# A change to a kernel

A Trainium2 kernel in raw Bass. Each change is traced through the code before it is run; then its result is given, and at the end why.

## The inputs

From the reference program:

~~~python
D_MODEL = 1024
BATCH = 1
SEQ = 1024
DEPTH = 1
N_Q_HEADS = 8
N_KV_HEADS = 2
HEAD_DIM = 64
GQA_GROUP = N_Q_HEADS // N_KV_HEADS
ATTN_WIDTH = N_Q_HEADS * HEAD_DIM
KV_WIDTH = N_KV_HEADS * HEAD_DIM
WINDOW = 128
BLOCK = 128
N_BUCKETS = 32
MAX_DISTANCE = 128
POOL_WINDOWS = (2, 4, 8, 16)
N_POOL_GROUPS = len(POOL_WINDOWS)
POOL_WIDTH = D_MODEL // 2
POOL_GROUP_DIM = POOL_WIDTH // N_POOL_GROUPS
MIX_WIDTH = ATTN_WIDTH + POOL_WIDTH
IN_WIDTH = ATTN_WIDTH + 2 * KV_WIDTH + POOL_WIDTH
D_FF = 2816
MACARON_WEIGHT = 0.5
PLE_DIM = 256
EPS = 1e-6
NEG_INF = -1e30
kernel_name = "hybrid_swa_sink_pool_macaron_ple"
_drawn_inputs = setup_inputs
def setup_inputs(seed: int = 0) -> dict:
    key = jax.random.key(seed)
    ks = jax.random.split(key, 24)
    f32 = jnp.float32
    def nrm(k, shape, scale):
        return jax.random.normal(k, shape, f32) * scale
    def gain(k, shape):
        return 1.0 + 0.05 * jax.random.normal(k, shape, f32)
    L = DEPTH
    return {
        "x": nrm(ks[0], (BATCH, SEQ, D_MODEL), 1.0),
        "p": nrm(ks[1], (DEPTH, BATCH, SEQ, PLE_DIM), 1.0),
        "ffn1_norm": gain(ks[2], (L, D_MODEL)),
        "ffn1_w_gu": nrm(ks[3], (L, D_MODEL, 2 * D_FF), D_MODEL ** -0.5),
        "ffn1_w_down": nrm(ks[4], (L, D_FF, D_MODEL), D_FF ** -0.5),
        "mix_norm": gain(ks[5], (L, D_MODEL)),
        "w_in": nrm(ks[6], (L, D_MODEL, IN_WIDTH), D_MODEL ** -0.5),
        "q_norm": gain(ks[7], (L, HEAD_DIM)),
        "k_norm": gain(ks[8], (L, HEAD_DIM)),
        "rel_bias": nrm(ks[9], (N_BUCKETS, N_Q_HEADS), 0.5),
        "sinks": nrm(ks[10], (L, N_Q_HEADS), 1.0),
        "pool_w": nrm(ks[11], (L, N_POOL_GROUPS, POOL_GROUP_DIM, POOL_GROUP_DIM), POOL_GROUP_DIM ** -0.5),
        "pool_scale": gain(ks[12], (L, POOL_WIDTH)),
        "w_out": nrm(ks[13], (L, MIX_WIDTH, D_MODEL), MIX_WIDTH ** -0.5),
        "ffn2_norm": gain(ks[14], (L, D_MODEL)),
        "ffn2_w_gu": nrm(ks[15], (L, D_MODEL, 2 * D_FF), D_MODEL ** -0.5),
        "ffn2_w_down": nrm(ks[16], (L, D_FF, D_MODEL), D_FF ** -0.5),
        "ple_norm": gain(ks[17], (L, D_MODEL)),
        "ple_w_gate": nrm(ks[18], (L, D_MODEL, D_MODEL), D_MODEL ** -0.5),
        "ple_b_gate": nrm(ks[19], (L, D_MODEL), 0.02),
        "ple_w_proj": nrm(ks[20], (L, PLE_DIM, D_MODEL), PLE_DIM ** -0.5),
        "ple_post_norm": gain(ks[21], (L, D_MODEL)),
    }
def setup_inputs(seed=0):
    import zlib
    import numpy as np
    out = dict(_drawn_inputs(seed))
    spreads = {}
    factors = {'ffn1_norm': 2.8,
     'q_norm': 8.0,
     'k_norm': 8.0,
     'sinks': 178.351,
     'ffn2_norm': 3.611,
     'ple_norm': 25.298,
     'ple_b_gate': 62.304,
     'ple_post_norm': 9.432,
     'rel_bias': 3.211,
     'pool_scale': 4.248}
    for name, (base, spread) in spreads.items():
        noise = np.random.default_rng([zlib.crc32(name.encode()), seed]).standard_normal(out[name].shape)
        drawn = base * np.exp(spread * noise) if base else spread * noise
        out[name] = __import__('jax').numpy.asarray(drawn.astype(out[name].dtype))
    for name, factor in factors.items():
        out[name] = (out[name] * factor).astype(out[name].dtype)
    return out
~~~

## The kernel

This version passes the check below. Parts that the changes do not touch are left out, as marked.

~~~python
import math
from contextlib import ExitStack
import numpy as np
import concourse.bass as bass
from concourse import mybir
F32 = mybir.dt.float32
F32R = mybir.dt.float32r
ACT = mybir.ActivationFunctionType
ALU = mybir.AluOpType
P = 128
D_MODEL = 1024
SEQ = 1024
N_Q_HEADS = 8
N_KV_HEADS = 2
HEAD_DIM = 64
ATTN_WIDTH = N_Q_HEADS * HEAD_DIM
KV_WIDTH = N_KV_HEADS * HEAD_DIM
N_BUCKETS = 32
MAX_DISTANCE = 128
WINDOW = 128
POOL_WINDOWS = (2, 4, 8, 16)
POOL_WIDTH = D_MODEL // 2
D_FF = 2816
PLE_DIM = 256
MACARON_WEIGHT = 0.5
EPS = 1e-6
NEG_INF = -1e30
KT = D_MODEL // P
PT_TILES = PLE_DIM // P
HALF = SEQ // 2
NB = SEQ // P
HB = NB // 2
HPK = N_Q_HEADS // N_KV_HEADS
NG = len(POOL_WINDOWS)
HALO = max(POOL_WINDOWS)
FT = D_FF // P
GF = 2
GROUPS = FT // GF
UNIT = KT * P
SKEW = 3 * P
C_G = {"ffn1": 0, "mix": 8, "ffn2": 16, "ple": 24, "post": 32}
C_BGATE, C_PSCALE, C_QN, C_KN, C_SINK, C_EPS, C_EPSQ = 40, 48, 52, 53, 54, 62, 63
N_SMALL = 64
C_GAIN = [C_G["ffn1"], C_G["mix"], C_G["ffn2"], C_G["ple"]]
K_ID, K_ONES, K_BLK, K_RC = 0, P, 2 * P, 3 * P
N_CONST = K_RC + NG * HALO
W_PROJ, W_FFN1 = 0, 2
FFN_UNITS = 3 * FT
W_IN = W_FFN1 + FFN_UNITS
N_IN = 10
W_OUT = W_IN + N_IN
W_FFN2 = W_OUT + KT
W_GATE = W_FFN2 + FFN_UNITS
N_UNITS = W_GATE + KT
NRAW = 2
N_MIXU = 2 * N_IN + 2 * KT
S_PROJ, S_POOLW = 0, 2
S_FFN1 = S_POOLW + 1
S_MIX = S_FFN1 + FFN_UNITS
S_FFN2 = S_MIX + N_MIXU
S_GATE = S_FFN2 + FFN_UNITS
LAG = 5
MIX_SLOTS = 2 * GF
DN_SLOT = 2 * GF
GU = 2 * FT
RES_FFN = 2 * KT * GROUPS
RES_MIX = 2 * KT
COL_Q, COL_K, COL_V, COL_U = 0, 4, 5, 6
def mix_plan():
    def win(a, what, i=0):
        return ("win", a, what, i)
    plan = [win(0, "k"), ("norm", 3), win(0, "v"), ("qks", 0, "k", 0), win(0, "q", 0), ("vt", 0)]
    order = [win(0, "q", t) for t in range(1, HPK)] + [win(0, "u", g) for g in range(NG)] + [win(1, "k")]
    for j, step in enumerate(order):
        plan.append(step)
        if j < HPK:
            plan.append(("qks", 0, "q", j))
        plan += [("tile", 3, k) for k in range(2 * j, 2 * j + 2) if k <= KT]
    fill = [win(1, "v")] + [win(1, "q", t) for t in range(HPK)] + [win(1, "u", g) for g in range(NG - 1)]
    ready = {0: [("qks", 1, "k", 0)], 1: [("vt", 1)], 2: [("qks", 1, "q", 0)], 3: [("qks", 1, "q", 1)],
             4: [("qks", 1, "q", 2)], 5: [("qks", 1, "q", 3)]}
    for u in range(NB):
        plan.append(("scores", u))
        plan += ready.get(u, [])
        if u < NG:
            plan.append(("prep", 0, u))
        plan.append(fill[u])
        if u:
            plan.append(("pv", u - 1))
        plan.append(("probs", u))
        if 1 <= u <= NG:
            plan.append(("pool", 0, u - 1))
    plan += [win(1, "u", NG - 1), ("pv", NB - 1)]
    for u in range(NB, 2 * NB):
        plan.append(("scores", u))
        if u - NB < NG:
            plan.append(("prep", 1, u - NB))
        plan.append(("wout", 0, u - NB))
        if u > NB:
            plan.append(("pv", u - 1))
        plan.append(("probs", u))
        if 1 <= u - NB <= NG:
            plan.append(("pool", 1, u - NB - 1))
    plan += [("norm", 4), ("pv", 2 * NB - 1)]
    for d in range(KT):
        plan.append(("wout", 1, d))
# ... lines 107 to 109 left out
PLAN = mix_plan()
WIN_ORDER = [[(s[2], s[3]) for s in PLAN if s[0] == "win" and s[1] == a] for a in (0, 1)]
assert all(len(x) == N_IN for x in WIN_ORDER)
def dram_unit(what, i):
    return W_IN + {"q": COL_Q, "k": COL_K, "v": COL_V, "u": COL_U}[what] + i
MAIN = [("proj", a, d) for a in (0, 1) for d in range(KT)]
MAIN += [s for s in PLAN if s[0] in ("win", "pool", "wout")]
MAIN += [("gate", a, d) for a in (0, 1) for d in range(KT)]
MAIN_AT = {s: n for n, s in enumerate(MAIN)}
MIXU = [s for s in PLAN if s[0] in ("win", "wout")]
MIXU_AT = {s: m for m, s in enumerate(MIXU)}
assert len(MIXU) == N_MIXU and N_MIXU % MIX_SLOTS == 0
N_GATE0 = MAIN_AT[("gate", 0, 0)]
def unit_of(step):
    return dram_unit(step[2], step[3]) if step[0] == "win" else W_OUT + step[2]
# ... lines 125 to 141 left out
FREED = freed_table()
# ... lines 143 to 145 left out
QKS = [s for s in PLAN if s[0] == "qks"]
QKS_AT = {s[1:]: i for i, s in enumerate(QKS)}
POOLS = [(a, g) for a in (0, 1) for g in range(NG)]
def program(nc, xT, pT, units, poolw, small, const, onehot, rel, band, e_dram, out):
    with ExitStack() as ctx:
        cursor = [-(-nc.sbuf_base // 64) * 64]
        def place(name, shape, dt=F32, at=None):
            size = 4 * int(np.prod(shape[1:]))
            where = cursor[0] if at is None else at
            if at is None:
                cursor[0] += -(-size // 32) * 32
            return nc.alloc_sbuf_tensor_at(name, list(shape), dt, offset=where), where
# ... lines 158 to 181 left out
        const_sb, _ = place("const_sb", (P, N_CONST))
# ... lines 183 to 188 left out
        d_hi, _ = place("d_hi", (P, HALF), F32R)
        d_lo, _ = place("d_lo", (P, HALF), F32R)
# ... lines 191 to 195 left out
        UB = HALO + HALF
        ub, _ = place("ub", (P, NG, UB), at=dn_at)
        win_a, _ = place("win_a", (P, UB), at=dn_at + 4 * NG * UB)
        win_b, _ = place("win_b", (P, UB), at=dn_at + 4 * (NG + 1) * UB)
# ... lines 200 to 215 left out
        NEGM, SM, ES, DEN, RCP, MX = range(6)
        def col(c):
            return small_sb[:, c:c + 1]
        def tok(a):
            return slice(a * HALF, (a + 1) * HALF)
        def plain(ap):
            return ap.bitcast(F32)
        bank = [ctx.enter_context(nc.psum_tensor(f"bank{i}", [P, 512], F32)) for i in range(8)]
# ... lines 224 to 226 left out
        def sem(name):
            return ctx.enter_context(nc.semaphore(name))
# ... lines 229 to 243 left out
        main_made, main_copied, sig_made = sem("main_made"), sem("main_copied"), sem("sig_made")
        gate_made, up_made, silu_made, product_made = sem("gate_made"), sem("up_made"), sem("silu_made"), sem("product_made")
        act_rounded, act_split = sem("act_rounded"), sem("act_split")
        down_made, res_added = sem("down_made"), sem("res_added")
# ... lines 248 to 252 left out
        pool_in, pool_rounded, pool_split = sem("pool_in"), sem("pool_rounded"), sem("pool_split")
        scores_made, scores_biased, max_made, exp_made = sem("scores_made"), sem("scores_biased"), sem("max_made"), sem("exp_made")
        probs_normed, probs_turned, probsT_copied = sem("probs_normed"), sem("probs_turned"), sem("probsT_copied")
        pv_made, attn_rounded, attn_split = sem("pv_made"), sem("attn_rounded"), sem("attn_split")
        dve_step = sem("dve_step")
        y_made, y_out = sem("y_made"), sem("y_out")
        freed_sem = {"esq": e_square, "act": main_copied, "lo": pool_split, "res": res_added, "sig": sig_made}
        assert FREED[MAIN_AT[PLAN[0]]][1] == 1
        def copied(step):
            kind, value = FREED[MAIN_AT[step]]
            assert kind == "act"
            return value
        def h_count(nrm, k):
            return KT * nrm + k + 1
        def sq_count(nrm, k):
            return KT * nrm + k + 1
        def acc_count(nrm, k):
            return (KT - 1) * nrm + k
        block = ctx.enter_context(nc.Block())
        def store(sp, n):
            a, d = n // KT, n % KT
            sp.wait_ge(y_made, n + 1)
            sp.dma_start(out[d * P:(d + 1) * P, tok(a)], x_sb[:, d, tok(a)]).then_inc(y_out, 16)
        @block.sync
        def _(sp):
            def load(n, src, size=UNIT):
                if n >= NRAW:
                    sp.wait_ge(unit_split, n - NRAW + 1)
                sp.dma_start(raw[n % NRAW][:, 0:size], src).then_inc(raw_in[n % NRAW], 16)
# ... lines 282 to 317 left out
            ffn_loads(W_FFN2, S_FFN2, [W_GATE + j for j in range(MIX_SLOTS)])
            sp.wait_ge(down_made, 2 * RES_FFN)
            sp.dma_start(e_sb[1][:, :, :], e_dram[1, :, 0:KT, :]).then_inc(e_in[1], 16)
            for m in range(MIX_SLOTS, 2 * KT):
# ... lines 322 to 328 left out
        def _(pool):
            def split(raw_tile, hi, lo, rounded):
                pool.tensor_scalar(hi, raw_tile, 1.0, 1.0, ALU.mult, ALU.mult).then_inc(unit_hi, 1)
                pool.wait_ge(unit_hi, rounded)
                pool.tensor_tensor(lo, raw_tile, plain(hi), ALU.subtract).then_inc(unit_split, 1)
            def unit(n, hi, lo, size=UNIT):
                pool.wait_ge(raw_in[n % NRAW], 16 * (n // NRAW + 1))
                split(raw[n % NRAW][:, 0:size], hi, lo, n + 1)
            def slot_unit(n, s):
                unit(n, w_hi[s][:, :], w_lo[s][:, :])
            def ffn_units(ph, s0):
                per = 3 * GF
                with pool.Fori(0, GROUPS - 1) as g:
                    for j in range(per):
                        n = s0 + 2 * GF + j
                        if j < GF:
                            s, used, count = DN_SLOT + j, gate_made, g * (2 * GF) + (ph * GU + 1)
                        else:
                            s = j - GF
                            used, count = up_made, g * (2 * GF) + (ph * GU + GF + s // 2 + 1)
                        pool.wait_ge(used, count)
                        pool.wait_ge(raw_in[n % NRAW], g * (16 * per // NRAW) + 16 * (n // NRAW + 1))
                        pool.tensor_tensor(tick[:, :], zero[:, :], zero[:, :], ALU.add)
                        split(raw[n % NRAW][:, :], w_hi[s][:, :], w_lo[s][:, :], g * per + (n + 1))
                pool.wait_ge(gate_made, (ph + 1) * GU - 2 * GF + 1)
                for j in range(GF):
                    slot_unit(s0 + FFN_UNITS - GF + j, DN_SLOT + j)
                for s in range(MIX_SLOTS):
                    if s == 2:
                        a = acc[1][:, :]
                        for k in range(1, KT):
                            pool.wait_ge(square_made, sq_count(4 * ph + 3, k))
                            if k >= 2:
                                pool.wait_ge(squares_added, acc_count(4 * ph + 3, k - 1))
                            pool.tensor_tensor(a, a, sq[k % 2][:, :], ALU.add).then_inc(squares_added, 1)
                    pool.wait_ge(up_made, (ph + 1) * GU - GF + s // 2 + 1)
                    slot_unit(s0 + FFN_UNITS + s, s)
            pool.memset(zero[:, :], 0.0).then_inc(zero_made, 1)
# ... lines 367 to 372 left out
            for k in range(1, KT):
                pool.wait_ge(e_square, KT + k + 1)
                if k >= 2:
                    pool.wait_ge(e_added[1], k - 1)
                pool.tensor_tensor(eacc[1][:, :], eacc[1][:, :], esq[k % 4][:, :], ALU.add).then_inc(e_added[1], 1)
            pool.wait_ge(main_made, 2 * KT)
            ffn_units(0, S_FFN1)
            for m in range(MIX_SLOTS, N_MIXU):
                pool.wait_ge(main_made, MAIN_AT[MIXU[m - MIX_SLOTS]] + 1)
                slot_unit(S_MIX + m, m % MIX_SLOTS)
            for s in range(MIX_SLOTS):
                pool.wait_ge(main_made, MAIN_AT[MIXU[N_MIXU - MIX_SLOTS + s]] + 1)
                slot_unit(S_FFN2 + s, s)
            pool.wait_ge(pool_in, 2 * NG)
            pool.wait_ge(v_turned, 2)
            ffn_units(1, S_FFN2)
            for m in range(MIX_SLOTS, 2 * KT):
                pool.wait_ge(main_made, N_GATE0 + m - MIX_SLOTS + 1)
                slot_unit(S_GATE + m, m % MIX_SLOTS)
        @block.tensor
        def _(pe):
            def three(ps, whi, wlo, vhi, vlo, first, last):
                pe.matmul(ps, whi, vhi, start=first, stop=False)
                pe.matmul(ps, whi, vlo, start=False, stop=False)
                return pe.matmul(ps, wlo, vhi, start=False, stop=last)
            def wait_sum_bank(use):
                i = BANK7_AT[use]
                if i:
                    kind, *which = BANK7[i - 1]
                    done = {"e": e_std, "norm": std_made, "qks": qk_std, "vt": v_copied}[kind]
                    pe.wait_ge(done, (QKS_AT[tuple(which)] if kind == "qks" else which[0]) + 1)
            def wait_main_bank(n):
                if n >= 2:
                    kind, value = FREED[n - 2]
                    pe.wait_ge(freed_sem[kind], value)
            def norm_sum(nrm):
                pe.wait_ge(squares_added, acc_count(nrm, KT - 1))
                wait_sum_bank(("norm", nrm))
                pe.matmul(sum_bank[:, :], ones, acc[nrm % 2][:, :], start=True, stop=True).then_inc(sum_made, 1)
            def e_sums(a):
                pe.wait_ge(e_added[a], KT - 1)
                wait_sum_bank(("e", a))
                pe.matmul(sum_bank[:, :], ones, eacc[a][:, :], start=True, stop=True).then_inc(e_sum, 1)
            def eight(ps, s, a, nrm=None, order=range(KT), ahead=None):
                for k in order:
                    if nrm is not None:
                        pe.wait_ge(h_split, h_count(nrm, k))
                    if ahead and k == 0:
                        ahead()
                    c = slice(k * P, (k + 1) * P)
                    last = three(ps[:, :], w_hi[s][:, c], w_lo[s][:, c], h_hi[:, k, tok(a)], h_lo[:, k, tok(a)],
                                 k == order[0], k == order[-1])
                return last
            def ffn(ph, s0):
                per = 3 * GF
                def gate_up(g, i, nrm=None, between=None):
                    a, f = i // GF, i % GF
                    if nrm is None:
                        pe.wait_ge(h_split, h_count(4 * ph + a, KT - 1))
                    if i >= 2:
                        pe.wait_ge(product_made, g * (2 * GF) + (ph * GU + i - 1))
                    pe.wait_ge(unit_split, g * per + (s0 + 2 * f + 1))
                    eight(gate_bank[i % 2], 2 * f, a, nrm).then_inc(gate_made, 1)
                    if between:
                        between()
                    pe.wait_ge(unit_split, g * per + (s0 + 2 * f + 2))
                    eight(up_bank[i % 2], 2 * f + 1, a).then_inc(up_made, 1)
                def down_tiles(g, a, tiles, fs):
                    for d in tiles:
                        r = a * KT + d
                        if r >= 3 and fs[0] == 0:
                            pe.wait_ge(res_added, g * (2 * KT) + (ph * (RES_FFN + RES_MIX) + r - 2))
                        c = slice(d * P, (d + 1) * P)
                        for f in fs:
                            last = three(down_bank[r % 3][:, :], w_hi[DN_SLOT + f][:, c], w_lo[DN_SLOT + f][:, c],
                                         act_hi[:, f, tok(a)], act_lo[:, f, tok(a)], f == 0, f == GF - 1)
                        if fs[-1] == GF - 1:
                            last.then_inc(down_made, 1)
                def down(g, a):
                    pe.wait_ge(act_split, g * (2 * GF) + (ph * GU + GF * (a + 1)))
                    pe.wait_ge(unit_split, g * per + (s0 + per))
                    down_tiles(g, a, range(KT), range(GF))
                if ph == 0:
                    pe.wait_ge(band_copied, N_Q_HEADS)
                    pe.wait_ge(e_square, 2 * KT - 1)
                    gate_up(0, 0, nrm=0, between=lambda: norm_sum(1))
                    pe.wait_ge(e_square, 2 * KT)
                    gate_up(0, 1)
                    gate_up(0, 2, nrm=1)
                    e_sums(0)
                    gate_up(0, 3)
                    e_sums(1)
                    for a in (0, 1):
                        down(0, a)
                with pe.Fori(1 - ph, GROUPS - 1) as g:
                    for i in range(2 * GF):
                        gate_up(g, i)
                    for a in (0, 1):
                        down(g, a)
                g = GROUPS - 1
                for i in range(2 * GF - 1):
                    gate_up(g, i)
                down(g, 0)
                gate_up(g, 2 * GF - 1, between=lambda: norm_sum(4 * ph + 2))
                assert GF == 2
                down_tiles(g, 1, range(3), (0,))
                pe.wait_ge(act_split, (ph + 1) * GU)
                down_tiles(g, 1, range(3), (1,))
                down_tiles(g, 1, range(3, KT), range(GF))
# ... lines 482 to 489 left out
            for a in (0, 1):
                for d in range(KT):
# ... lines 492 to 495 left out
                    for k in range(PT_TILES):
                        c = slice((j * PT_TILES + k) * P, (j * PT_TILES + k + 1) * P)
                        last = three(main_bank[n % 2][:, :], w_hi[s][:, c], w_lo[s][:, c],
                                     act_hi[:, k, tok(a)], act_lo[:, k, tok(a)], k == 0, k == PT_TILES - 1)
                    last.then_inc(main_made, 1)
                    if n == 1:
                        norm_sum(0)
            ffn(0, S_FFN1)
            def pv(u):
                b = u // 2
                pe.wait_ge(probsT_copied, u + 1)
                pe.wait_ge(v_copied, b // HB + 1)
                if u:
                    pe.wait_ge(attn_split, u)
                kbs = (1,) if b == 0 else (0, 1)
                for kb in kbs:
                    last = pe.matmul(pv_bank[:, :], v_sb[:, b - 1 + kb, :], probsT[:, kb, :],
                                     start=kb == kbs[0], stop=kb == 1)
                last.then_inc(pv_made, 1)
# ... lines 515 to 579 left out
                        def ahead():
                            pv(2 * NB - 1)
                            pe.wait_ge(attn_split, 2 * NB)
# ... lines 583 to 600 left out
        def _(act):
            def square(nrm, k, src):
                dst = acc[nrm % 2] if k == 0 else sq[k % 2]
                if k == 0:
                    if nrm >= 2:
                        act.wait_ge(sum_made, nrm - 1)
                elif k <= 2:
                    if nrm >= 1:
                        act.wait_ge(squares_added, acc_count(nrm, 0))
                else:
                    act.wait_ge(squares_added, acc_count(nrm, k - 2))
                act.activation(dst[:, :], src, ACT.Square).then_inc(square_made, 1)
            def std(nrm):
                act.wait_ge(sum_made, nrm + 1)
                if nrm >= 2:
                    act.wait_ge(h_normed, h_count(nrm - 2, KT - 1))
                act.activation(rstd[nrm % 2][:, :], sum_bank[:, :], ACT.Sqrt, bias=col(C_EPS),
                               scale=1.0 / D_MODEL).then_inc(std_made, 1)
            def round_h(nrm, k):
                act.wait_ge(h_normed, h_count(nrm, k))
                act.activation(h_hi[:, k, tok(nrm % 2)], hn[k % 2][:, :], ACT.Copy).then_inc(h_rounded, 1)
            def ffn(ph):
                def silu_tile(g, i):
                    act.wait_ge(gate_made, g * (2 * GF) + (ph * GU + i + 1))
                    act.activation(silu[i % 2][:, :], gate_bank[i % 2][:, :], ACT.Silu).then_inc(silu_made, 1)
                def round_tile(g, i):
                    act.wait_ge(product_made, g * (2 * GF) + (ph * GU + i + 1))
                    act.activation(act_hi[:, i % GF, tok(i // GF)], prod[i % 2][:, :], ACT.Copy).then_inc(act_rounded, 1)
                if ph == 0:
                    for k in range(KT):
                        act.wait_ge(x_in[2 + k // (KT // 2)], 16)
                        square(1, k, x_sb[:, k, tok(1)])
                    std(1)
                    for i in range(4):
                        act.wait_ge(e_out[i], 16 * (2 * KT // 4))
                    silu_tile(0, 0)
                    act.wait_ge(band_out, 16 * N_Q_HEADS)
                    for k in range(KT):
                        round_h(1, k)
                    round_tile(0, 0)
                    for i in (1, 2):
                        silu_tile(0, i)
                        round_tile(0, i)
                    e_root(0)
                    silu_tile(0, 3)
                    round_tile(0, 3)
                    e_root(1)
                    act.wait_ge(e_added[0], KT - 1)
                    act.wait_ge(e_added[1], KT - 1)
                    skewed = bass.AP(tensor=band.tensor, offset=P - 1, ap=[[SKEW - 1, P], [P * SKEW, N_Q_HEADS], [1, 2 * P]])
                    act.dma_start(bias[:, :, :], skewed).then_inc(bias_in, 16)
                    for a in (0, 1):
                        act.wait_ge(e_rstd, a + 1)
                        act.dma_start(e_dram[a, :, KT, :], eacc[a][:, :]).then_inc(re_out[a], 16)
                with act.Fori(1 - ph, GROUPS - 1) as g:
                    for i in range(2 * GF):
                        silu_tile(g, i)
                        round_tile(g, i)
                g = GROUPS - 1
                r0 = ph * (RES_FFN + RES_MIX) + 2 * KT * g
                for i in range(2 * GF - 1):
                    silu_tile(g, i)
                    round_tile(g, i)
                for k in range(KT):
                    act.wait_ge(res_added, r0 + k + 1)
                    square(4 * ph + 2, k, x_sb[:, k, tok(0)])
                silu_tile(g, 2 * GF - 1)
                std(4 * ph + 2)
                round_tile(g, 2 * GF - 1)
                for k in range(KT):
                    round_h(4 * ph + 2, k)
                    act.wait_ge(res_added, r0 + KT + k + 1)
                    square(4 * ph + 3, k, x_sb[:, k, tok(1)])
            act.dma_start(const_sb[:, :], const).then_inc(const_in, 16)
            act.dma_start(small_sb[:, :], small).then_inc(small_in, 16)
            act.dma_start(oh_sb[:, :], onehot).then_inc(oh_in, 16)
# ... lines 677 to 686 left out
            def e_root(a):
                act.wait_ge(e_sum, a + 1)
                act.activation(eacc[a][:, :], sum_bank[:, :], ACT.Sqrt, bias=col(C_EPS), scale=1.0 / D_MODEL).then_inc(e_std, 1)
            def e_tile(n):
                a, d = n // KT, n % KT
                act.wait_ge(main_made, n + 1)
                if n >= 4:
                    act.wait_ge(e_out[n % 4], 16 * (n // 4))
# ... lines 695 to 799 left out
        def _(dve):
            steps = [0]
            def link(ins):
                steps[0] += 1
                ins.then_inc(dve_step, 1)
                dve.wait_ge(dve_step, steps[0])
            def accumulate(nrm, k):
                dve.wait_ge(square_made, sq_count(nrm, k))
                if k >= 2:
                    dve.wait_ge(squares_added, acc_count(nrm, k - 1))
                a = acc[nrm % 2][:, :]
                dve.tensor_tensor(a, a, sq[k % 2][:, :], ALU.add).then_inc(squares_added, 1)
            def reciprocal(nrm):
                r = rstd[nrm % 2][:, :]
                dve.wait_ge(std_made, nrm + 1)
                dve.reciprocal(r, r).then_inc(rstd_made, 1)
                dve.wait_ge(rstd_made, nrm + 1)
            def norm_tile(nrm, k):
                if h_count(nrm, k) > 2:
                    dve.wait_ge(h_split, h_count(nrm, k) - 2)
                g = C_GAIN[nrm // 2] + k
                dve.scalar_tensor_tensor(hn[k % 2][:, :], x_sb[:, k, tok(nrm % 2)], col(g), rstd[nrm % 2][:, :],
                                         ALU.mult, ALU.mult).then_inc(h_normed, 1)
            def split_tile(nrm, k):
                dve.wait_ge(h_rounded, h_count(nrm, k))
                a = tok(nrm % 2)
                dve.tensor_tensor(h_lo[:, k, a], hn[k % 2][:, :], plain(h_hi[:, k, a]), ALU.subtract).then_inc(h_split, 1)
            def tile(nrm, k):
                if k < KT:
                    norm_tile(nrm, k)
                if k:
                    split_tile(nrm, k - 1)
            def e_reciprocal(a):
                dve.wait_ge(e_std, a + 1)
                dve.reciprocal(eacc[a][:, :], eacc[a][:, :]).then_inc(e_rstd, 1)
            def ffn(ph):
                def product(g, i):
                    t = ph * GU + i + 1
                    dve.wait_ge(up_made, g * (2 * GF) + t)
                    dve.wait_ge(silu_made, g * (2 * GF) + t)
                    if i >= 2:
                        dve.wait_ge(act_split, g * (2 * GF) + t - 2)
                    dve.tensor_tensor(prod[i % 2][:, :], silu[i % 2][:, :], up_bank[i % 2][:, :], ALU.mult).then_inc(product_made, 1)
                    dve.wait_ge(act_rounded, g * (2 * GF) + t)
                    f, a = i % GF, tok(i // GF)
                    dve.tensor_tensor(act_lo[:, f, a], prod[i % 2][:, :], plain(act_hi[:, f, a]), ALU.subtract).then_inc(act_split, 1)
                def residual(g, r):
                    dve.wait_ge(down_made, g * (2 * KT) + (ph * RES_FFN + r + 1))
                    x = x_sb[:, r % KT, tok(r // KT)]
                    dve.scalar_tensor_tensor(x, down_bank[r % 3][:, :], MACARON_WEIGHT, x, ALU.mult, ALU.add).then_inc(res_added, 1)
                if ph == 0:
                    for k in range(1, KT):
                        accumulate(1, k)
                    reciprocal(1)
                    for k in range(KT + 1):
                        tile(1, k)
                    for i in range(3):
                        product(0, i)
                    e_reciprocal(0)
                    product(0, 3)
                    for r in range(2 * KT):
                        residual(0, r)
                    e_reciprocal(1)
                with dve.Fori(1 - ph, GROUPS - 1) as g:
                    for i in range(2 * GF):
                        product(g, i)
                    for r in range(2 * KT):
                        residual(g, r)
                g, na = GROUPS - 1, 4 * ph + 2
                for i in range(2 * GF - 1):
                    product(g, i)
                for k in range(KT):
                    residual(g, k)
                    if k >= 2:
                        accumulate(na, k - 1)
                accumulate(na, KT - 1)
                reciprocal(na)
                norm_tile(na, 0)
                product(g, 2 * GF - 1)
                for k in range(KT):
                    residual(g, KT + k)
                    if k + 1 < KT:
                        norm_tile(na, k + 1)
                    split_tile(na, k)
            dve.memset(rel_sb[N_BUCKETS:N_BUCKETS + 1, :], 1.0).then_inc(rel_one, 1)
            dve.wait_ge(rel_one, 1)
            dve.wait_ge(rel_in, 16)
            dve.wait_ge(const_in, 16)
            for h in range(N_Q_HEADS):
                dve.tensor_scalar(relb[:, h, :], const_sb[0:N_BUCKETS + 1, K_ONES:K_ONES + P], rel_sb[:, h:h + 1], None,
                                  ALU.mult).then_inc(rel_spread, 1)
            dve.wait_ge(p_in, 16)
            for k in range(PT_TILES):
                dve.tensor_copy(act_hi[:, k, :], p_raw[:, k, :]).then_inc(p_rounded, 1)
            for k in range(PT_TILES):
                dve.wait_ge(p_rounded, k + 1)
                dve.tensor_tensor(act_lo[:, k, :], p_raw[:, k, :], plain(act_hi[:, k, :]), ALU.subtract).then_inc(p_split, 1)
            def e_accumulate(k):
                dve.wait_ge(e_square, k + 1)
                if k >= 2:
                    dve.wait_ge(e_added[0], k - 1)
                dve.tensor_tensor(eacc[0][:, :], eacc[0][:, :], esq[k % 4][:, :], ALU.add).then_inc(e_added[0], 1)
            dve.wait_ge(small_in, 16)
            for k in range(1, KT):
# ... lines 904 to 910 left out
                if k < 4:
                    e_accumulate(k + 4)
            ffn(0)
            link(dve.memset(ub[:, :, 0:HALO], 0.0))
            dve.wait_ge(bias_in, 16)
            for step in PLAN:
                kind = step[0]
# ... lines 918 to 924 left out
                elif kind == "qks":
# ... lines 926 to 930 left out
                    dve.scalar_tensor_tensor(t, t, col(C_KN if what == "k" else C_QN), qb[j % 2][:, :],
                                             ALU.mult, ALU.mult).then_inc(qk_normed, 1)
                elif kind == "scores":
                    u = step[1]
                    kv, off = u % 2, (P if u < 2 else 0)
                    dve.wait_ge(scores_made, u + 1)
                    for h in range(HPK):
                        c = (h % 2) * 2 * P
                        hh = kv * HPK + h
                        dve.tensor_tensor_reduce(probs[:, h, off:], score_bank[h // 2][:, c + off:c + 2 * P],
                                                 bias[:, hh, off:], 1.0, col(C_SINK + hh), ALU.add, ALU.max,
                                                 stats[:, MX, h:h + 1]).then_inc(scores_biased, 1)
                    dve.wait_ge(scores_biased, HPK * (u + 1))
                    link(dve.tensor_scalar(stats[:, NEGM, :], stats[:, MX, :], -1.0, None, ALU.mult))
                    c = C_SINK + kv * HPK
                    dve.tensor_tensor(stats[:, SM, :], stats[:, NEGM, :], small_sb[:, c:c + HPK], ALU.add).then_inc(max_made, 1)
                    dve.wait_ge(exp_made, u + 1)
                    link(dve.tensor_tensor(stats[:, RCP, :], stats[:, DEN, :], stats[:, ES, :], ALU.add))
                    link(dve.reciprocal(stats[:, RCP, :], stats[:, RCP, :]))
                    for h in range(HPK):
                        dve.tensor_scalar(probs[:, h, off:], probs[:, h, off:], stats[:, RCP, h:h + 1], None,
                                          ALU.mult).then_inc(probs_normed, 1)
                elif kind == "pv":
                    u = step[1]
                    b, p0 = u // 2, (u % 2) * HEAD_DIM
                    at = (slice(p0, p0 + HEAD_DIM), slice(0, HPK), slice(b * P, (b + 1) * P))
                    dve.wait_ge(attn_rounded, u + 1)
                    dve.tensor_tensor(h_lo[at], pv_bank[p0:p0 + HEAD_DIM, :].rearrange("p (h q) -> p h q", h=HPK),
                                      plain(h_hi[at]), ALU.subtract).then_inc(attn_split, 1)
                elif kind == "prep":
                    a, g = step[1:]
                    u, w, i = ub[:, g, :], POOL_WINDOWS[g], POOLS.index((a, g))
                    if i:
                        dve.wait_ge(pool_in, i)
                    dve.wait_ge(main_copied, copied(("win", a, "u", g)))
                    s, reach = u, 1
                    bufs = [win_a, win_b]
                    while reach < w:
                        dst = bufs[0][:, :]
                        bufs.reverse()
                        lo = 2 * reach - 1
                        link(dve.tensor_tensor(dst[:, lo:UB], s[:, lo:UB], s[:, lo - reach:UB - reach], ALU.add))
                        s, reach = dst, 2 * reach
                    body = slice(2 * HALO, UB) if a == 0 else slice(HALO, UB)
                    ins = dve.scalar_tensor_tensor(s[:, body], s[:, body], 1.0 / w, u[:, body], ALU.mult, ALU.subtract)
                    if a == 0:
                        first = slice(HALO, 2 * HALO)
                        link(ins)
                        c = K_RC + g * HALO
                        link(dve.tensor_tensor(s[:, first], s[:, first], const_sb[:, c:c + HALO], ALU.mult))
                        ins = dve.tensor_tensor(s[:, first], s[:, first], u[:, first], ALU.subtract)
                    link(ins)
                    if i:
                        dve.wait_ge(main_made, MAIN_AT[("pool", *POOLS[i - 1])] + 1)
                    link(dve.tensor_copy(d_hi[:, :], s[:, HALO:UB]))
                    link(dve.tensor_tensor(d_lo[:, :], s[:, HALO:UB], plain(d_hi[:, :]), ALU.subtract))
                    dve.tensor_copy(u[:, 0:HALO], u[:, HALF:UB]).then_inc(pool_in, 1)
                elif kind == "pool":
                    n, a, g = MAIN_AT[step], *step[1:]
                    dve.wait_ge(pool_rounded, POOLS.index((a, g)) + 1)
                    dve.scalar_tensor_tensor(h_lo[:, HPK + g, tok(a)], main_bank[n % 2][:, :], col(C_PSCALE + g),
                                             plain(h_hi[:, HPK + g, tok(a)]), ALU.mult, ALU.subtract).then_inc(pool_split, 1)
                elif kind == "wout":
                    n, a, d = MAIN_AT[step], *step[1:]
                    if d == 0:
                        dve.wait_ge(res_added, RES_FFN + a * KT)
                    dve.wait_ge(main_made, n + 1)
                    x = x_sb[:, d, tok(a)]
                    dve.tensor_tensor(x, x, main_bank[n % 2][:, :], ALU.add).then_inc(res_added, 1)
                    if d >= 2:
                        accumulate(4 + a, d - 1)
            ffn(1)
            def finish(m):
                a, d = m // KT, m % KT
                e = e_sb[a][:, d, :]
                x = x_sb[:, d, tok(a)]
                dve.wait_ge(e_in[a], 32)
                link(dve.scalar_tensor_tensor(e, e, col(C_G["post"] + d), re_sb[:, a, :], ALU.mult, ALU.mult))
                dve.wait_ge(sig_made, m + 1)
                link(dve.tensor_tensor(e, e, silu[m % 2][:, :], ALU.mult))
                dve.tensor_tensor(x, x, e, ALU.add).then_inc(y_made, 1)
# ... lines 1012 to 1017 left out
def build(nc, xT, pT, units, poolw, small, const, onehot, rel, out):
    band = nc.dram_tensor("band", (N_Q_HEADS, P, SKEW), F32, kind="Internal").ap()
    e_dram = nc.dram_tensor("e_dram", (2, P, KT + 1, HALF), F32, kind="Internal").ap()
    program(nc, xT, pT, units, poolw, small, const, onehot, rel, band, e_dram, out)
def constants():
    c = np.zeros((P, N_CONST), np.float32)
    c[:, K_ID:K_ID + P] = np.eye(P)
    c[:, K_ONES:K_ONES + P] = 1.0
    c[:, K_BLK:K_BLK + P] = np.kron(np.eye(P // HEAD_DIM), np.ones((HEAD_DIM, HEAD_DIM)))
    for g, w in enumerate(POOL_WINDOWS):
        c[:, K_RC + g * HALO:K_RC + (g + 1) * HALO] = 1.0 / np.minimum(np.arange(HALO) + 1, w)
    return c
def onehots():
    oh = np.zeros((N_BUCKETS + 1, SKEW), np.float32)
    half = N_BUCKETS // 2
    for i in range(SKEW):
        n = 2 * P - 1 - i
        if 0 <= n < WINDOW:
            b = n if n < half else min(N_BUCKETS - 1, half + int(
                math.log(n / half) / math.log(MAX_DISTANCE / half) * (N_BUCKETS - half) + 1e-9))
            oh[b, i] = 1.0
        else:
            oh[N_BUCKETS, i] = NEG_INF
    return oh
def pack_ffn(w_gu, w_down):
    gu = w_gu.reshape(KT, P, 2, GROUPS, GF, P).transpose(3, 4, 2, 1, 0, 5).reshape(GROUPS, 2 * GF, P, UNIT)
    dn = w_down.reshape(GROUPS, GF, P, D_MODEL)
    return np.concatenate([gu, dn], axis=1).reshape(FFN_UNITS, P, UNIT)
def pack_square(w):
    n = w.shape[1] // P
    return w.reshape(KT, P, n, P).transpose(2, 1, 0, 3).reshape(n, P, UNIT)
def kernel(x, p, ffn1_norm, ffn1_w_gu, ffn1_w_down, mix_norm, w_in, q_norm, k_norm,
# ... lines 1050 to 1063 left out
    def by_partition(v):
        return np.asarray(v)[0].reshape(-1, P).T
    def twice(v):
        return np.tile(np.asarray(v)[0], P // HEAD_DIM)[:, None]
# ... lines 1068 to 1079 left out
    args = [nc.dram_tensor(f"in_{k}", v.shape, mybir.dt.from_np(v.dtype), kind="ExternalInput").ap()
            for k, v in arrays.items()]
    out = nc.dram_tensor("outT", (D_MODEL, SEQ), F32, kind="ExternalOutput").ap()
# ... lines 1083 to 1086 left out
~~~

## The check

Each version is built for the chip and then run in the instruction-level simulator with its race detector on. The run must end, and the outputs must be finite and agree with the reference within bounds. A version can fail by a data race, a semaphore race, a deadlock, NaN or inf, wrong values, a read of memory that it has not written, or a refusal by the build. The simulator fills memory that was never written with NaN and refuses most reads of bytes that still belong to an earlier tile.

## Change 1, to the kernel above

~~~diff
--- before.py
+++ after.py
@@ -59,6 +59,7 @@
 S_MIX = S_FFN1 + FFN_UNITS
 S_FFN2 = S_MIX + N_MIXU
 S_GATE = S_FFN2 + FFN_UNITS
+EARLY = 4
 LAG = 5
 MIX_SLOTS = 2 * GF
 DN_SLOT = 2 * GF
@@ -71,36 +72,41 @@
         return ("win", a, what, i)
     plan = [win(0, "k"), ("norm", 3), win(0, "v"), ("qks", 0, "k", 0), win(0, "q", 0), ("vt", 0)]
     order = [win(0, "q", t) for t in range(1, HPK)] + [win(0, "u", g) for g in range(NG)] + [win(1, "k")]
+    tiles = [1] * HPK + [2] * HPK
     for j, step in enumerate(order):
         plan.append(step)
         if j < HPK:
             plan.append(("qks", 0, "q", j))
-        plan += [("tile", 3, k) for k in range(2 * j, 2 * j + 2) if k <= KT]
+        plan += [("tile", 3, k) for k in range(sum(tiles[:j]), sum(tiles[:j + 1])) if k <= KT]
+        if step == win(0, "u", 0):
+            plan.append(("prep", 0, 0))
     fill = [win(1, "v")] + [win(1, "q", t) for t in range(HPK)] + [win(1, "u", g) for g in range(NG - 1)]
     ready = {0: [("qks", 1, "k", 0)], 1: [("vt", 1)], 2: [("qks", 1, "q", 0)], 3: [("qks", 1, "q", 1)],
              4: [("qks", 1, "q", 2)], 5: [("qks", 1, "q", 3)]}
     for u in range(NB):
         plan.append(("scores", u))
         plan += ready.get(u, [])
+        plan.append(fill[u])
         if u < NG:
-            plan.append(("prep", 0, u))
-        plan.append(fill[u])
+            plan.append(("pool", 0, u))
+            if u + 1 < NG:
+                plan.append(("prep", 0, u + 1))
+        if fill[u] == win(1, "u", 0):
+            plan.append(("prep", 1, 0))
         if u:
             plan.append(("pv", u - 1))
         plan.append(("probs", u))
-        if 1 <= u <= NG:
-            plan.append(("pool", 0, u - 1))
     plan += [win(1, "u", NG - 1), ("pv", NB - 1)]
     for u in range(NB, 2 * NB):
-        plan.append(("scores", u))
-        if u - NB < NG:
-            plan.append(("prep", 1, u - NB))
-        plan.append(("wout", 0, u - NB))
+        g = u - NB
+        plan += [("scores", u), ("wout", 0, g)]
+        if g < NG:
+            plan.append(("pool", 1, g))
+            if g + 1 < NG:
+                plan.append(("prep", 1, g + 1))
         if u > NB:
             plan.append(("pv", u - 1))
         plan.append(("probs", u))
-        if 1 <= u - NB <= NG:
-            plan.append(("pool", 1, u - NB - 1))
     plan += [("norm", 4), ("pv", 2 * NB - 1)]
     for d in range(KT):
         plan.append(("wout", 1, d))
@@ -254,7 +260,7 @@
         scores_made, scores_biased, max_made, exp_made = sem("scores_made"), sem("scores_biased"), sem("max_made"), sem("exp_made")
         probs_normed, probs_turned, probsT_copied = sem("probs_normed"), sem("probs_turned"), sem("probsT_copied")
         pv_made, attn_rounded, attn_split = sem("pv_made"), sem("attn_rounded"), sem("attn_split")
-        dve_step = sem("dve_step")
+        dve_step, pool_step = sem("dve_step"), sem("pool_step")
         y_made, y_out = sem("y_made"), sem("y_out")
         freed_sem = {"esq": e_square, "act": main_copied, "lo": pool_split, "res": res_added, "sig": sig_made}
         assert FREED[MAIN_AT[PLAN[0]]][1] == 1
@@ -336,6 +342,33 @@
                 split(raw[n % NRAW][:, 0:size], hi, lo, n + 1)
             def slot_unit(n, s):
                 unit(n, w_hi[s][:, :], w_lo[s][:, :])
+            steps = [0]
+            def link(ins):
+                steps[0] += 1
+                ins.then_inc(pool_step, 1)
+                pool.wait_ge(pool_step, steps[0])
+            def pool_input(a, g):
+                u, w, i = ub[:, g, :], POOL_WINDOWS[g], POOLS.index((a, g))
+                if i:
+                    pool.wait_ge(pool_in, i)
+                pool.wait_ge(main_copied, copied(("win", a, "u", g)))
+                s, t, reach = u, win_a[:, :], 1
+                while reach < w:
+                    lo = 2 * reach - 1
+                    link(pool.tensor_tensor(t[:, lo:UB], s[:, lo:UB], s[:, lo - reach:UB - reach], ALU.add))
+                    s, t, reach = t, (win_b if reach == 1 else s)[:, :], 2 * reach
+                body = slice(HALO, UB)
+                if a == 0:
+                    first, c = slice(HALO, 2 * HALO), K_RC + g * HALO
+                    link(pool.tensor_tensor(s[:, first], s[:, first], const_sb[:, c:c + HALO], ALU.mult))
+                    body = slice(2 * HALO, UB)
+                link(pool.tensor_scalar(s[:, body], s[:, body], 1.0 / w, 1.0, ALU.mult, ALU.mult))
+                link(pool.tensor_tensor(s[:, HALO:UB], s[:, HALO:UB], u[:, HALO:UB], ALU.subtract))
+                if i:
+                    pool.wait_ge(main_made, MAIN_AT[("pool", *POOLS[i - 1])] + 1)
+                link(pool.tensor_scalar(d_hi[:, :], s[:, HALO:UB], 1.0, 1.0, ALU.mult, ALU.mult))
+                link(pool.tensor_tensor(d_lo[:, :], s[:, HALO:UB], plain(d_hi[:, :]), ALU.subtract))
+                pool.tensor_scalar(u[:, 0:HALO], u[:, HALF:UB], 1.0, 1.0, ALU.mult, ALU.mult).then_inc(pool_in, 1)
             def ffn_units(ph, s0):
                 per = 3 * GF
                 with pool.Fori(0, GROUPS - 1) as g:
@@ -377,12 +410,15 @@
                 pool.tensor_tensor(eacc[1][:, :], eacc[1][:, :], esq[k % 4][:, :], ALU.add).then_inc(e_added[1], 1)
             pool.wait_ge(main_made, 2 * KT)
             ffn_units(0, S_FFN1)
-            for m in range(MIX_SLOTS, N_MIXU):
-                pool.wait_ge(main_made, MAIN_AT[MIXU[m - MIX_SLOTS]] + 1)
-                slot_unit(S_MIX + m, m % MIX_SLOTS)
-            for s in range(MIX_SLOTS):
-                pool.wait_ge(main_made, MAIN_AT[MIXU[N_MIXU - MIX_SLOTS + s]] + 1)
-                slot_unit(S_FFN2 + s, s)
+            pool.wait_ge(down_made, RES_FFN)
+            link(pool.memset(ub[:, :, 0:HALO], 0.0))
+            for step in PLAN:
+                if step[0] in ("win", "wout"):
+                    m = MIXU_AT[step] + MIX_SLOTS
+                    pool.wait_ge(main_made, MAIN_AT[step] + 1)
+                    slot_unit(S_MIX + m, m % MIX_SLOTS)
+                elif step[0] == "prep":
+                    pool_input(*step[1:])
             pool.wait_ge(pool_in, 2 * NG)
             pool.wait_ge(v_turned, 2)
             ffn_units(1, S_FFN2)
@@ -425,7 +461,7 @@
                 return last
             def ffn(ph, s0):
                 per = 3 * GF
-                def gate_up(g, i, nrm=None, between=None):
+                def gate(g, i, nrm=None):
                     a, f = i // GF, i % GF
                     if nrm is None:
                         pe.wait_ge(h_split, h_count(4 * ph + a, KT - 1))
@@ -433,10 +469,13 @@
                         pe.wait_ge(product_made, g * (2 * GF) + (ph * GU + i - 1))
                     pe.wait_ge(unit_split, g * per + (s0 + 2 * f + 1))
                     eight(gate_bank[i % 2], 2 * f, a, nrm).then_inc(gate_made, 1)
-                    if between:
-                        between()
+                def up(g, i):
+                    a, f = i // GF, i % GF
                     pe.wait_ge(unit_split, g * per + (s0 + 2 * f + 2))
                     eight(up_bank[i % 2], 2 * f + 1, a).then_inc(up_made, 1)
+                def gate_up(g, i, nrm=None):
+                    gate(g, i, nrm)
+                    up(g, i)
                 def down_tiles(g, a, tiles, fs):
                     for d in tiles:
                         r = a * KT + d
@@ -455,7 +494,8 @@
                 if ph == 0:
                     pe.wait_ge(band_copied, N_Q_HEADS)
                     pe.wait_ge(e_square, 2 * KT - 1)
-                    gate_up(0, 0, nrm=0, between=lambda: norm_sum(1))
+                    gate_up(0, 0, nrm=0)
+                    norm_sum(1)
                     pe.wait_ge(e_square, 2 * KT)
                     gate_up(0, 1)
                     gate_up(0, 2, nrm=1)
@@ -470,11 +510,15 @@
                     for a in (0, 1):
                         down(g, a)
                 g = GROUPS - 1
-                for i in range(2 * GF - 1):
-                    gate_up(g, i)
+                gate_up(g, 0)
+                gate_up(g, 1)
+                gate(g, 2)
                 down(g, 0)
-                gate_up(g, 2 * GF - 1, between=lambda: norm_sum(4 * ph + 2))
+                up(g, 2)
+                norm_sum(4 * ph + 2)
+                gate_up(g, 3)
                 assert GF == 2
+                pe.wait_ge(act_split, (ph + 1) * GU - 1)
                 down_tiles(g, 1, range(3), (0,))
                 pe.wait_ge(act_split, (ph + 1) * GU)
                 down_tiles(g, 1, range(3), (1,))
@@ -658,17 +702,22 @@
                         round_tile(g, i)
                 g = GROUPS - 1
                 r0 = ph * (RES_FFN + RES_MIX) + 2 * KT * g
-                for i in range(2 * GF - 1):
+                for i in range(2):
                     silu_tile(g, i)
                     round_tile(g, i)
+                silu_tile(g, 2)
                 for k in range(KT):
                     act.wait_ge(res_added, r0 + k + 1)
                     square(4 * ph + 2, k, x_sb[:, k, tok(0)])
-                silu_tile(g, 2 * GF - 1)
+                round_tile(g, 2)
                 std(4 * ph + 2)
-                round_tile(g, 2 * GF - 1)
+                for k in range(EARLY):
+                    round_h(4 * ph + 2, k)
+                silu_tile(g, 3)
+                round_tile(g, 3)
                 for k in range(KT):
-                    round_h(4 * ph + 2, k)
+                    if EARLY + k < KT:
+                        round_h(4 * ph + 2, EARLY + k)
                     act.wait_ge(res_added, r0 + KT + k + 1)
                     square(4 * ph + 3, k, x_sb[:, k, tok(1)])
             act.dma_start(const_sb[:, :], const).then_inc(const_in, 16)
@@ -866,21 +915,22 @@
                     for r in range(2 * KT):
                         residual(g, r)
                 g, na = GROUPS - 1, 4 * ph + 2
-                for i in range(2 * GF - 1):
+                for i in range(2):
                     product(g, i)
                 for k in range(KT):
                     residual(g, k)
                     if k >= 2:
                         accumulate(na, k - 1)
                 accumulate(na, KT - 1)
+                product(g, 2)
                 reciprocal(na)
-                norm_tile(na, 0)
-                product(g, 2 * GF - 1)
+                for k in range(EARLY):
+                    tile(na, k)
+                product(g, 3)
                 for k in range(KT):
                     residual(g, KT + k)
-                    if k + 1 < KT:
-                        norm_tile(na, k + 1)
-                    split_tile(na, k)
+                    if EARLY + k <= KT:
+                        tile(na, EARLY + k)
             dve.memset(rel_sb[N_BUCKETS:N_BUCKETS + 1, :], 1.0).then_inc(rel_one, 1)
             dve.wait_ge(rel_one, 1)
             dve.wait_ge(rel_in, 16)
@@ -911,7 +961,6 @@
                 if k < 4:
                     e_accumulate(k + 4)
             ffn(0)
-            link(dve.memset(ub[:, :, 0:HALO], 0.0))
             dve.wait_ge(bias_in, 16)
             for step in PLAN:
                 kind = step[0]
@@ -957,34 +1006,6 @@
                     dve.wait_ge(attn_rounded, u + 1)
                     dve.tensor_tensor(h_lo[at], pv_bank[p0:p0 + HEAD_DIM, :].rearrange("p (h q) -> p h q", h=HPK),
                                       plain(h_hi[at]), ALU.subtract).then_inc(attn_split, 1)
-                elif kind == "prep":
-                    a, g = step[1:]
-                    u, w, i = ub[:, g, :], POOL_WINDOWS[g], POOLS.index((a, g))
-                    if i:
-                        dve.wait_ge(pool_in, i)
-                    dve.wait_ge(main_copied, copied(("win", a, "u", g)))
-                    s, reach = u, 1
-                    bufs = [win_a, win_b]
-                    while reach < w:
-                        dst = bufs[0][:, :]
-                        bufs.reverse()
-                        lo = 2 * reach - 1
-                        link(dve.tensor_tensor(dst[:, lo:UB], s[:, lo:UB], s[:, lo - reach:UB - reach], ALU.add))
-                        s, reach = dst, 2 * reach
-                    body = slice(2 * HALO, UB) if a == 0 else slice(HALO, UB)
-                    ins = dve.scalar_tensor_tensor(s[:, body], s[:, body], 1.0 / w, u[:, body], ALU.mult, ALU.subtract)
-                    if a == 0:
-                        first = slice(HALO, 2 * HALO)
-                        link(ins)
-                        c = K_RC + g * HALO
-                        link(dve.tensor_tensor(s[:, first], s[:, first], const_sb[:, c:c + HALO], ALU.mult))
-                        ins = dve.tensor_tensor(s[:, first], s[:, first], u[:, first], ALU.subtract)
-                    link(ins)
-                    if i:
-                        dve.wait_ge(main_made, MAIN_AT[("pool", *POOLS[i - 1])] + 1)
-                    link(dve.tensor_copy(d_hi[:, :], s[:, HALO:UB]))
-                    link(dve.tensor_tensor(d_lo[:, :], s[:, HALO:UB], plain(d_hi[:, :]), ALU.subtract))
-                    dve.tensor_copy(u[:, 0:HALO], u[:, HALF:UB]).then_inc(pool_in, 1)
                 elif kind == "pool":
                     n, a, g = MAIN_AT[step], *step[1:]
                     dve.wait_ge(pool_rounded, POOLS.index((a, g)) + 1)
~~~

### Trace

1. Hunks in order.
 - `EARLY = 4`: a constant.
 - `mix_plan`: `tile` steps spread out; `prep` and `pool` moved earlier; win/wout order to be checked.
 - `pool_step`: one new semaphore.
 - `link`, `pool_input` on GpSimd: touch `ub`, `win_a`, `win_b`, `d_hi`, `d_lo`, `const_sb`, `pool_in`.
 - GpSimd main: `down_made` wait, `ub` halo memset, walk over PLAN with slot m%4.
 - PE `ffn`: `gate`/`up` separated; `norm_sum(1)` after up 0; tail is gate 2, down 0, up 2, norm_sum, gate/up 3, down 1.
 - ACT and DVE tails follow that order, with four early h tiles.
 - DVE loses the halo memset and the `prep` branch.

2. Plan. `tiles=[1]*4+[2]*4`: j=0..3 give tiles 0..3, j=4 gives 4,5, j=5 gives 6,7, j=6 gives 8 (9 is cut by k<=KT), j=7 none. Tile 8, the last split, precedes the `tile` slot of `win(1,"k")`, so tok(1) of h is split earlier in PLAN than its reader. The win order stays k,v,q0..3,u0..3,k1,v1,q,u and wout stays last, so MIXU is unchanged. prep(0,0) follows u0; pool(0,u), prep(0,u+1) follow fill[u] for u=0..3; prep(1,0) follows win(1,u,0) at u=5; pool(1,g), prep(1,g+1) follow wout(0,g). Every prep i stands after pool i-1, and its own u copy is earlier: win(1,u,3) stands before the second loop, prep(1,3) at g=2. POOLS order matches.

3. Weight units. Old: unit m waits for MIXU[m-4]. New: `m = MIXU_AT[step] + MIX_SLOTS`, wait `MAIN_AT[step] + 1`: the same pairing, first m=4. Its last four m are N_MIXU..N_MIXU+3=39 (N_MIXU=36), so `S_MIX + m` = S_FFN2+0..3 and m%4 = 0..3. Same as the removed second loop.

4. Does the in-order GpSimd stream now stall PE in a cycle? A prep holds back later units. fill[0] is MIXU 11, loaded at MIXU 7 (u1); only prep(0,0) precedes that, needing ACT's copy of u0. prep(0,1) needs main_made of pool(0,0), which PE reaches after fill[0]. In the middle, prep(1,0) needs pool(0,3), at u=3. Last, prep(1,3) needs pool(1,2), just ahead of it, whose input is prep(1,2). Every printed wait points to the same or an earlier PLAN step. The PE and ACT bodies for these steps are left out; PE's pool step presumably waits on `pool_in`, the only remaining increment after d_lo.

5. Main banks. pool(0,0)=n follows fill[0]=n-1; fill[1]=n+1 needs fill[0]'s copy, pool(0,1) at n+2 needs pool_split of pool(0,0). DVE meets that after scores(0) and qks, before pv. No inversion. `freed_table` is left out; it supplies those counts.

6. Window sums for w=16. reach 1: u -> win_a, lo 1; then t is win_b. reach 2: win_a -> win_b, lo 3; t becomes the old s, win_a. reach 4: win_b -> win_a, lo 7. reach 8: win_a -> win_b, lo 15. Is any unwritten column read? Reach 8 reads from 15-8=7, written from 7 on; the result is used from 16. For w=2 only win_a is used. Scaling: a=0 multiplies 16..31 by K_RC and 32.. by 1/w, then subtracts u over 16:528. Same formula as removed. The Trainium skill on GPSIMD warns that consecutive Pool instructions are no barrier between Q7 cores; every dependent pair carries `link`. The last halo copy u[0:16] <- u[512:528] is unlinked, but carries `pool_in`, and the next prep waits `pool_in` i.

7. Memory of `ub` at dn_at. It overlays weights of the down slots, judging by the name and the waits. `pool.wait_ge(down_made, RES_FFN)`: 2*8*11=176, all FFN1 down tiles, so PE's reads are over. The memset touches columns 0:16, ACT's copies 16:528: disjoint. Reloading for FFN2 follows `pool_in >= 8`; the chain inside each prep is linked. May ACT overwrite u for a=1 while GpSimd reads? ACT's pool(0,g) in PLAN precedes win(1,u,g), and pool(0,g)'s main_made follows the d tiles of prep(0,g). The halo copy u[0:16] <- u[512:528] comes after d_lo and signals `pool_in`, though, so main_made implies it if PE waited `pool_in`; that count comes after the d tiles too, so it is the same event.

8. `const_sb` on GpSimd: there is no `const_in` wait in `pool_input`. DVE waits `const_in` 16 before `rel_spread`; band work and PE's `ones` sums depend on the constants, `gate_up(0,0)` waits `band_copied`, and GpSimd waits `down_made` 176 after those. The bytes are ordered transitively. Reuse of d_hi and d_lo by the next prep waits main_made of the previous pool. Operands are SBUF only, and `tensor_scalar` into an F32R tile is the form `split` uses; no PSUM is touched, which GpSimd could not reach.

9. h overwritten too soon by earlier pools? pool(0,0) output goes to h[:,4,tok(0)]; the last win(0,*) is u3, before it on PE, and main_made of pool(0,0) covers it, since the skill's TensorE page says matmuls complete in order. pool(1,0) stands after win(1,u,3). wout(1,0) stands after pool(1,3) at g=3. Closed.

10. FFN head: `norm_sum(1)` after up 0. up 0 needs unit s0+2 and no norm-1 data; the `e_square` 2*KT wait still stands before gate 1. Closed.

11. FFN tail, ph=0, g=10 (base 40). PE gate 2 waits product_made 41, then down 0 waits act_split 42: DVE products 0,1. ACT does silu 2 before the squares. DVE runs residuals 0..7 with accumulates 1..7, then product 2, which waits up_made 43: PE's up 2 after down 0. ACT round 2 follows square 7, which needs residual 7 and accumulate 5, both before product 2. norm_sum needs accumulate 7, also before it. No cycle.
 std then lets reciprocal go; tiles 0..3 on DVE give norms 0..3, splits 0..2; ACT rounds 0..3. norm 3 waits the split of tile 1, done in tile 2. silu 3 needs gate 3, which waits product_made 42. product 3 waits ACT round 3. Then residual(8), tile 4: norm 4 and split 3; ACT rounds 4, squares tile 0 of tok(1). The trip k=4 does tile 8, split 7; later trips residual only. All eight splits occur.

12. Buffers in that tail. Is h tok(0) still read when round_h writes? Gates/ups 0,1 read tok(0); 2,3 read tok(1); std follows sum_made, behind up 1. gate bank 0 and silu[0]: product 0 done before gate 2. up bank 0: the same wait. prod[0]: product 2 waits act_split 41. hn[k%2] keeps the two-back wait. Down banks: r=8..10 wait res_added r-2; the f=0 half reads product 2's act tile, and the new `act_split` 43 covers it; 44 covers f=1.

13. GpSimd in the tail: mix slots 0,1 wait up_made 43 (up 2), slots 2,3 wait 44 after the norm-3 additions. Those additions need tok(1) residuals, which need only dn units already split. ph=1 repeats this with offset 44. sq reuse waits acc_count 21, all of norm 2.

14. DVE without prep: the first `link` now counts from 0 and its target follows `steps`. No remaining DVE line reads ub or d tiles.

15. Weighing: no fault was found. The riskiest new access is GpSimd's use of the `ub` overlay and the `d_hi`/`d_lo` reuse, closed by `pool.wait_ge(down_made, RES_FFN)` and the main_made wait of the previous pool. What remains is the unprinted PE and ACT bodies. The forecast is a pass.

Verdict before the run: it passes the check (chance of passing: 86 in 100).

### Result

The version passed the check.

## Why change 1 passed

A near version failed with a data race:

~~~text
RaceCondition: Single-core race (core 0)
READ(act_hi_66) without proper synchronization with prior op WRITE(act_hi_66) which is Activation instruction #197, but this READ is only synchronized with Activation instructions through #196.
Prior Instruction I-5185 : ACT Activation wait:S[product_made]>=43 out=[dt.float32r@act_hi_66_set+512:[[2048, 128], [1, 512]]] in=[dt.float32@prod0_70_set:[[512, 128], [1, 512]], 0, 1, 0] func=ActivationFunctionType.Copy  update:S[act_rounded]++1
[cut]
~~~

From that version to this one:

~~~diff
--- before.py
+++ after.py
@@ -519,4 +519,5 @@
                 gate_up(g, 3)
                 assert GF == 2
+                pe.wait_ge(act_split, (ph + 1) * GU - 1)
                 down_tiles(g, 1, range(3), (0,))
                 pe.wait_ge(act_split, (ph + 1) * GU)
~~~

The weakest place is the PE tail's first read of act tile 2, `down_tiles(g, 1, range(3), (0,))`. ACT writes that `act_hi` tile in `round_tile(g, 2)`. With `g` = 10 and `ph` = 0 its wait is `product_made` >= 43, as in I-5185, and the offset of 512 is f = 0, `tok(1)`.

Before the change, DVE ran products 0 to 2 before the residuals and accumulates. PE's `norm_sum(4 * ph + 2)` waits for `squares_added` 21, so it implied `act_split` 43. The change puts `product(g, 2)` after `accumulate(na, KT - 1)`, and ACT's `round_tile(g, 2)` after the eight squares. `norm_sum` now implies square 7 only. Gate 3's wait, `product_made` 42, is also too low.

The added `pe.wait_ge(act_split, (ph + 1) * GU - 1)` asks for 43 (87 for `ph` = 1). DVE raises it after waiting for `act_rounded`, so it covers `act_hi` and `act_lo`.

The near version differs by that line alone. The message names the write and says that the read is ordered through #196 only, one before #197: likely square 7 and the round. The PE reader, not printed, is likely the f = 0 pass. The rule comes from the message: a read must be synchronised with the prior write. No run shows the chip.

The trace in hindsight. Step 12 decided it: "the new `act_split` 43 covers it". It did not say that the old `norm_sum` gave this order before the move. Step 15 ranked the `ub` overlay and the `d_hi`/`d_lo` reuse as riskiest, while the near version shows the act tile wait to be critical.

Step 13 is false where tok(1) residuals "need only dn units already split". They also need act tiles 2 and 3, hence gates and ups 2 and 3 from slots 0 to 3. Those units are split earlier, so no cycle follows. Step 2's "for u=0..3" holds for `pool(0,u)` only: `prep(0,u+1)` stops at u=2, by `if u + 1 < NG`.

Steps 4, 5, 7, 9 and 14 rest partly on left-out PE, ACT, DVE or `freed_table` lines. The pass settles these orders for the simulated run, not for the chip.

To carry over. When a change moves a producer later on its queue, find each reader that was ordered only through a later step of that queue, such as the accumulates that `norm_sum` waits for here, and check that a wait with the right count covers it, itself or through another engine as `act_split` does here.
